# A change to a kernel

A Trainium2 kernel in raw Bass. Each change is traced through the code before it is run; then its result is given, and at the end why.

## The inputs

From the reference program:

~~~python
D_MODEL = 1024
BATCH = 1
SEQ = 512
DEPTH = 2
CHUNK = 64
N_MIXERS = 3
ROPE_THETA = 10000.0
NORM_EPS = 1e-6
D_FF = 2816
FFN_RES = 0.5
A_HEADS = 16
A_KV_HEADS = 2
A_HEAD_DIM = 64
A_WINDOW = 128
A_WIN_CHUNKS = A_WINDOW // CHUNK
B_HEADS = 16
B_Q_LORA = 384
B_KV_LORA = 256
B_NOPE = 64
B_ROPE = 32
B_V = 64
Q_BLOCK = 128
C_HEADS = 16
C_HEAD_DIM = 64
C_PREV_CHUNKS = 8
C_REL_CLIP = 128
N_A = len(range(0, DEPTH, N_MIXERS))
N_B = len(range(1, DEPTH, N_MIXERS))
N_C = len(range(2, DEPTH, N_MIXERS))
kernel_name = "hybrid_chunk_causal_swa_mla_relbias_macaron"
_drawn_inputs = setup_inputs
def setup_inputs(seed: int = 0) -> dict:
    key = jax.random.key(seed)
    ks = iter(jax.random.split(key, 32))
    f32 = jnp.float32
    def dense(shape, fan_in):
        return jax.random.normal(next(ks), shape, f32) * (fan_in ** -0.5)
    def gain(shape):
        return jnp.ones(shape, f32) + 0.05 * jax.random.normal(next(ks), shape, f32)
    x = jax.random.normal(next(ks), (BATCH, SEQ, D_MODEL), f32)
    return {
        "x": x,
        "ffn1_norm": gain((DEPTH, D_MODEL)),
        "ffn1_w_gate_up": dense((DEPTH, D_MODEL, 2 * D_FF), D_MODEL),
        "ffn1_w_down": dense((DEPTH, D_FF, D_MODEL), D_FF),
        "mix_norm": gain((DEPTH, D_MODEL)),
        "ffn2_norm": gain((DEPTH, D_MODEL)),
        "ffn2_w_gate_up": dense((DEPTH, D_MODEL, 2 * D_FF), D_MODEL),
        "ffn2_w_down": dense((DEPTH, D_FF, D_MODEL), D_FF),
        "a_w_in": dense((N_A, D_MODEL, (A_HEADS + 2 * A_KV_HEADS) * A_HEAD_DIM), D_MODEL),
        "a_sinks": 0.5 * jax.random.normal(next(ks), (N_A, A_HEADS), f32),
        "a_w_out": dense((N_A, A_HEADS * A_HEAD_DIM, D_MODEL), A_HEADS * A_HEAD_DIM),
        "b_w_in": dense((N_B, D_MODEL, B_Q_LORA + B_KV_LORA + B_ROPE), D_MODEL),
        "b_q_norm": gain((N_B, B_Q_LORA)),
        "b_kv_norm": gain((N_B, B_KV_LORA)),
        "b_w_q_up": dense((N_B, B_Q_LORA, B_HEADS * (B_NOPE + B_ROPE)), B_Q_LORA),
        "b_w_kv_up": dense((N_B, B_KV_LORA, B_HEADS * (B_NOPE + B_V)), B_KV_LORA),
        "b_w_out": dense((N_B, B_HEADS * B_V, D_MODEL), B_HEADS * B_V),
        "c_w_in": dense((N_C, D_MODEL, 3 * C_HEADS * C_HEAD_DIM), D_MODEL),
        "c_rel_bias": 0.5 * jax.random.normal(next(ks), (N_C, 2 * C_REL_CLIP + 1, C_HEADS), f32),
        "c_w_out": dense((N_C, C_HEADS * C_HEAD_DIM, D_MODEL), C_HEADS * C_HEAD_DIM),
        "final_norm": gain((D_MODEL,)),
    }
def setup_inputs(seed=0):
    import zlib
    import numpy as np
    out = dict(_drawn_inputs(seed))
    spreads = {}
    factors = {'mix_norm': 3.292, 'a_sinks': 64.0, 'b_q_norm': 8.0, 'b_kv_norm': 6.095}
    for name, (base, spread) in spreads.items():
        noise = np.random.default_rng([zlib.crc32(name.encode()), seed]).standard_normal(out[name].shape)
        drawn = base * np.exp(spread * noise) if base else spread * noise
        out[name] = __import__('jax').numpy.asarray(drawn.astype(out[name].dtype))
    for name, factor in factors.items():
        out[name] = (out[name] * factor).astype(out[name].dtype)
    return out
~~~

## The kernel

This version passes the check below. Parts that the changes do not touch are left out, as marked.

~~~python
from contextlib import ExitStack
import numpy as np
import concourse.bass as bass
from concourse import mybir
F32 = mybir.dt.float32
F32R = mybir.dt.float32r
ALU = mybir.AluOpType
ACT = mybir.ActivationFunctionType
AX = mybir.AxisListType
P = 128
D = 1024
S = 512
F = 2816
KD = D // P
TT = S // P
LAYERS = 2
EPS = 1e-6
CHUNK = 64
NC = S // CHUNK
HD = 64
# ... lines 21 to 24 left out
KQ, KKV = 384 // P, 256 // P
KV_HEADS = 4
KV_COLS = KV_HEADS * 2 * HD
# ... lines 28 to 31 left out
SLOTS = 4
AHEAD = 3
WARM = 24
HN = S // 2
PAIRED = 4
# ... lines 37 to 39 left out
FFNS = 2 * LAYERS
def ffn_units():
    def gate(a, b):
# ... lines 43 to 46 left out
UNITS = ffn_units()
NU = len(UNITS)
DOWN_END = [max(u for u, k in enumerate(UNITS) if k[:2] == ("D", g)) for g in range(2)]
UNIT_OF = {k[1]: u for u, k in enumerate(UNITS) if k[0] == "G"}
PERM = [(j % 2) * PAIRED + j // 2 for j in range(KD)]
FA, FB, FU, FC, FD, FE = range(6)
D_B21, D_B22, D_B11, T_1, T_3, T_2, T_4 = range(7)
P_X = {1: D_B11, 2: D_B21, 3: D_B22, 4: T_4, 5: T_1, 6: T_2, 7: T_3}
P_W = {1: (0, 0), 2: (0, 1), 6: (1, 0), 4: (2, 0), 7: (3, 0), 3: (3, 1)}
P_FILL = {1: FA, 2: FA, 6: FB, 5: FU, 4: FC, 3: FD, 7: FE}
def fill_count(f, kind, u):
    if u < 2:
        at = {FA: 0, FU: 1, FC: 2}[kind] if u == 0 else {FU: 3, FA: 4, FB: 5, FE: 6, FC: 9, FD: 10}[kind]
    elif kind in (FU, FA):
        at = (7 if kind == FU else 8) if u == 2 else 6 * u - (6 if kind == FU else 4)
    else:
        at = 6 * u - 1 + {FB: 0, FE: 2, FC: 4, FD: 5}[kind]
        if u == NU - 1 and kind != FB:
            at -= 1 if kind == FE else 2
    return (6 * NU - 3) * f + at + 1
# ... lines 67 to 72 left out
def product_count(f, q, u):
    return len(PRODUCTS) * f + PRODUCTS[q, u] + 1
# ... lines 75 to 83 left out
def silu_order():
    out = []
    for u in range(2, NU):
        if u > 2 and UNITS[u - 2][0] == "G":
            out.append((u - 2, 1))
        if UNITS[u - 1][0] == "G":
            out.append((u - 1, 0))
    return out + [(NU - 2, 1), (NU - 1, 0), (NU - 1, 1)]
SILU = {k: i for i, k in enumerate(silu_order())}
# ... lines 93 to 98 stand in the diff
    for f in range(FFNS):
        for u in range(1, NU):
            out[f, u] = met[where(f, u)]
            met[where(f, u)] += 1
    return out
CHAIN_TURN = turns(CHAIN, lambda f, u: (NU * f + u) % CHAIN)
SINGLE_TURN = turns(SINGLE, lambda f, u: u % SINGLE)
def chain_count(f, u, steps):
    return 16 * (3 * CHAIN_TURN[f, u] + steps)
# ... lines 108 to 113 left out
def combined():
    out = {}
    for q in range(2 * PAIRED):
        u = UNIT_OF[2 * q + 1] + 2
# ... lines 118 to 123 stand in the diff
    out = {u: [] for u in range(NU + 1)}
    for t in range(STD_AT, TILES):
        out[min(max(UNIT_OF[t] + 2, DOWN_END[1] + 1), NU)].append(t)
    return out
# ... lines 128 to 132 left out
def weight_blocks():
    down = [(LAST, P)] * KD
    first = down + [(KD, P)] * (2 + PAIRS) + [(KD, P)] * KD
# ... lines 136 to 140 left out
SEG_AT = [sum(len(seg) for seg in SEGMENTS[:i]) for i in range(FFNS + 1)]
N_LAST = SEG_AT[FFNS - 1]
def segment(n):
    return max(i for i in range(FFNS) if SEG_AT[i] <= n)
def slot(n):
    return (n - SEG_AT[segment(n)]) % SLOTS
# ... lines 147 to 191 left out
def kv_raw(w, slot):
    return w[:, slot, :, :].rearrange("p k m -> p (k m)")
# ... lines 194 to 200 left out
def slab(w, h, n):
    if n < N_LAST + SLOTS:
        return kv_raw(w, slot(n))
    i = 2 * (n - N_LAST - SLOTS)
    return h[:, i:i + 2, :].rearrange("p a s -> p (a s)")
def build(nc, x, gains, weights, a_sinks, consts, out):
    (ffn1_gu, ffn1_d, ffn1_e, ffn2_gu, ffn2_d, ffn2_e, a_in, a_out, b_in, b_qup, b_kvup, b_out, ffn_rows) = weights
    units_gu, units_d = [ffn1_gu[0], ffn2_gu[0], ffn1_gu[1], ffn2_gu[1]], [ffn1_d[0], ffn2_d[0], ffn1_d[1], ffn2_d[1]]
    with ExitStack() as ctx:
        def sb(name, shape, dt=F32):
            return ctx.enter_context(nc.sbuf_tensor(name, shape, dt))
        def sem(name):
            return ctx.enter_context(nc.semaphore(name))
        xT = sb("xT", [P, KD, S])
        BIG = KD * S
        MIX = 7 * PAIRED * 2 * HN
        with ExitStack() as shared:
            def over(name, shape):
                return shared.enter_context(nc.sbuf_tensor(name, shape, F32))
# ... lines 220 to 224 left out
            x_f = over("x_f", [P, 2 * TT, S])
            m_q, r_kv = over("m_q", [P, S]), over("r_kv", [P, S])
            over("pad_y", [P, MIX - 3 * BIG - 2 * S])
        with ExitStack() as shared:
            shared.enter_context(nc.sbuf_tensor("pad_h", [P, MIX], F32))
            x_tok = shared.enter_context(nc.sbuf_tensor("x_tok", [P, TT, D], F32))
            g_rows = shared.enter_context(nc.sbuf_tensor("g_rows", [P, P], F32))
        h_all = sb("h_all", [P, 7 * PAIRED * 2 * HN], F32R)
        y_all = sb("y_all", [P, 7 * PAIRED * 2 * HN], F32R)
        w_all = sb("w_all", [P, SLOTS, 2, KD * P], F32R)
# ... lines 235 to 242 left out
        st = sb("st", [P, 6, TT])
# ... lines 244 to 246 left out
        sm = sb("sm", [P, 2, 6, TT])
        work = sb("work", [P, 14 * S + HN])
        def rows_of(v, at, a, b):
            return v[:, at:at + a * b].rearrange("p (a b) -> p a b", a=a)
        h_hi, h_lo = rows_of(h_all, 0, KD, S), rows_of(h_all, BIG, KD, S)
        lat_hi, lat_lo = (rows_of(h_all, 2 * BIG + i * (KQ + KKV) * S, KQ + KKV, S) for i in range(2))
        y_hi, y_lo = rows_of(y_all, 0, KD, S), rows_of(y_all, BIG, KD, S)
        early = y_all[:, 6 * PAIRED * 2 * HN:7 * PAIRED * 2 * HN].rearrange("p (q l n) -> p q l n", q=PAIRED, l=2)
        h_mix, y_mix = (v[:, :].rearrange("p (k q l n) -> p k q l n", k=7, q=PAIRED, l=2) for v in (h_all, y_all))
        w_hi, w_lo = (w_all[:, :, i, :].rearrange("p s (k m) -> p s k m", m=P) for i in range(2))
        w_raw = x_f[:, :, :].rearrange("p a s -> p (a s)").rearrange("p (s k m) -> p s k m", s=SLOTS, m=P)
        r_raw = r_all[:, 0:SLOTS, :].rearrange("p s (k m) -> p s k m", m=P)
        r_flat = r_all[:, :, :].rearrange("p a b -> p (a b)")
        tables = r_flat[:, 9 * S:12 * S]
# ... lines 261 to 264 left out
            v = work[:, at:at + size]
            return v.rearrange("p (a b) -> p a b", a=shape[0]) if len(shape) == 2 else v
        chain = [view(i * S, S) for i in range(CHAIN)]
# ... lines 268 to 273 stand in the diff
        z_0 = view(11 * S + HN, S)
        s_1, u_3 = view(11 * S + 3 * HN, HN), view(13 * S, HN)
        u_2 = [view(13 * S + (1 + i) * HN, HN) for i in range(2)]
# ... lines 277 to 292 left out
        bank = [ctx.enter_context(nc.psum_tensor(f"bank{i}", [P, S], F32)) for i in range(8)]
        MISC = bank[2]
# ... lines 295 to 311 left out
        chain_sum = [sem(f"chain_sum{i}") for i in range(CHAIN)]
        single_sum = [sem(f"single_sum{i}") for i in range(SINGLE)]
        x_in = [sem(f"x_in{q}") for q in range(4)]
        c_in = sem("c_in")
        t_in = sem("t_in")
# ... lines 317 to 322 left out
        misc_full = sem("misc_full")
        misc_free = sem("misc_free")
# ... lines 325 to 330 left out
        acc_done = sem("acc_done")
# ... lines 332 to 336 left out
        fill_lo = sem("fill_lo")
        prod_done = sem("prod_done")
        e_1 = sem("e_1")
# ... lines 340 to 347 left out
        early_lo = sem("early_lo")
# ... lines 349 to 357 left out
        direct_lo = sem("direct_lo")
        mixed_hi = sem("mixed_hi")
        mixed_lo = sem("mixed_lo")
        x_copied = sem("x_copied")
# ... lines 362 to 392 left out
        tok_x = sem("tok_x")
        tok_sq = sem("tok_sq")
        tok_mean = sem("tok_mean")
# ... lines 396 to 401 stand in the diff
            return w_all[:, i, low, at:at + P]
        def fill(f, kind, u):
            raw = plain[(u + 2) % 3]
            linked = chain[(NU * f + u) % CHAIN]
            if kind == FA:
                return w_all[:, 0, 0, :], w_all[:, 0, 1, :], raw[:, 0:2 * S]
# ... lines 408 to 436 left out
        def _(sp):
# ... lines 438 to 463 left out
            def load_plain(f, u):
                if u >= 3 or f > 0:
                    fe, ue = (f, u - 3) if u >= 3 else (f - 1, u - 3 + NU)
                    sp.wait_ge(fill_lo, fill_count(fe, FC, ue))
                    if ue > 0:
                        sp.wait_ge(chain_sum[(NU * fe + ue) % CHAIN], chain_count(fe, ue, 3))
                dst, in_ = plain[(u + 2) % 3], plain_in[(u + 2) % 3]
                sp.dma_start(dst[:, 0:2 * S], unit_source(f, u, slice(0, 2 * S))).then_inc(in_, 16)
                sp.dma_start(dst[:, 2 * S:3 * S], unit_source(f, u, slice(2 * S, 3 * S))).then_inc(in_, 16)
# ... lines 473 to 483 left out
                if u > 0:
                    load_single(f, u)
                    load_plain(f, u)
# ... lines 487 to 509 stand in the diff
                n = SEG_AT[f]
                if f == FFNS - 1:
# ... lines 512 to 522 stand in the diff
                for j in range(KD):
                    load(n + j, cols(w, PERM[j] * P, P))
                return n + KD
            n = ffn(0, ffn1_e[0], 0)
            for j, col in enumerate((HEADS * HD, (HEADS + 2) * HD)):
# ... lines 528 to 573 left out
        def _(pool):
# ... lines 575 to 583 left out
            def link(f, u, step):
# ... lines 585 to 593 left out
                part = ((2, 0, 1)[step])
# ... lines 595 to 646 left out
            for i in range(TT):
                pool.wait_ge(tok_mean, i + 1)
                g.tensor_tensor(st[:, 1, i:i + 1], st[:, 0, i:i + 1], mhalf[:, 0:1], ALU.pow).then_inc(pow_done, 1)
        @block.scalar
        def _(act):
# ... lines 652 to 655 left out
            act.dma_start(sink[:, :], a_sinks.partition_broadcast(P)).then_inc(t_in, 16)
            def high(n, end):
# ... lines 658 to 661 left out
                act.wait_ge(raw_in[slot(n)], BLOCK_LOADS[n])
                if i < SLOTS:
                    q, u = ((2, NU - 1), (6, NU - 1), (4, NU - 1), (3, NU - 1))[i]
                    act.wait_ge(prod_done, product_count(f, q, u))
                elif n < N_LAST:
                    act.wait_ge(pe_done, n - SLOTS + 1)
                sl = slot(n)
# ... lines 669 to 675 stand in the diff
                    last = a.activation(w_hi[:, sl, 0:k, 0:m], w_raw[:, sl, 0:k, 0:m], ACT.Copy)
                if m == QD:
                    last = a.activation(behind(w_hi, sl, k), exchanged(w_raw, sl, k), ACT.Copy)
                last.then_inc(hi_done, 1)
            def high_fill(f, kind, u):
                if u >= NU:
                    return
                hi, _, src = fill(f, kind, u)
                if kind in (FA, FC):
                    act.wait_ge(plain_in[(u + 2) % 3], unit_count(f, u))
                elif kind == FE:
                    act.wait_ge(single_sum[u % SINGLE], single_count(f, u))
                elif u == 0:
                    act.wait_ge(chain_in[NU * f % CHAIN], 16 * (NU * f // CHAIN + 1))
                else:
                    act.wait_ge(chain_sum[(NU * f + u) % CHAIN], chain_count(f, u, {FU: 1, FB: 2, FD: 3}[kind]))
                ahead = 1 if kind in (FA, FC) else 2
                if u >= ahead:
                    q = {FA: 2, FB: 6, FU: 5, FC: 4, FD: 3, FE: 7}[kind]
                    act.wait_ge(prod_done, product_count(f, q, u - (2 if kind == FU else 1)))
                elif f > 0:
                    i = {FA: 0, FB: 1, FU: 1 + u % 2, FC: 2, FD: 3, FE: 3}[kind]
                    act.wait_ge(pe_done, max(n for n in range(SEG_AT[f - 1], SEG_AT[f]) if slot(n) == i) + 1)
                a.activation(hi, src, ACT.Copy).then_inc(fill_hi, 1)
            def high_direct(dst, i, q):
                a.activation(dst[:, 0:3, q, 0, :], x_pair[i][:, 0:3, :], ACT.Copy).then_inc(direct_hi, 1)
            def high_early(i, k, q):
                if k > PAIRED:
                    act.wait_ge(prod_done, product_count((k - 1) // PAIRED - 1, 3, DOWN_END[1]))
# ... lines 705 to 711 stand in the diff
                    act.wait_ge(direct_lo, combine_count(f, q - 2, False))
                    act.wait_ge(early_lo, PAIRED * f + q - 1)
                    act.wait_ge(x_sums, 3 * combine_count(f, q - 2, False))
                at = 0 if j % 2 else 2
                dst = x_pair[q % 2 if f else q][:, at:at + 2, :].rearrange("p a b -> p (a b)")
                gain = (G_FFN1, G_FFN2, G_FFN1 + KD, G_FFN2 + KD)[f] + c
                a.activation(dst, src, ACT.Copy, scale=gT[:, gain:gain + 1]).then_inc(pair_in, 1)
            count = {"sq": 0, "add": 0, "tiles": 0}
            def squared(src, first):
                if first:
                    a.activation(acc[:, :], src, ACT.Square).then_inc(sq_done, 1)
                    return
                c = count["add"]
                if c > 1:
                    act.wait_ge(acc_done, c - 1)
                a.activation(sq[:, (c + 1) % 2, :], src, ACT.Square).then_inc(sq_done, 1)
                count["add"] += 1
            def gained_high(dst, src, gain, block, first):
                act.wait_ge(evac_done, block + 1)
                a.activation(dst, src, ACT.Copy, scale=gT[:, gain:gain + 1]).then_inc(hhi_done, 1)
# ... lines 732 to 738 left out
            def pairs_out(n, f, begun=0):
# ... lines 740 to 742 left out
                for j in range(KD):
# ... lines 744 to 750 left out
                    if j % 2:
                        act.wait_ge(pair_in, 2 * PAIRED * f + j + 1)
                        high_direct(h_mix, (j // 2) % 2, j // 2)
                        high_early((j // 2) % 2, PAIRED * f + j // 2 + 1, j // 2)
                    squared(xT[:, PERM[j], :], j == 0)
                high_fill(f, FU, 1)
            def begin(f):
# ... lines 758 to 770 stand in the diff
            def silu(f, u, half):
                buf = g_1 if half else g_0[u % 2]
                act.wait_ge(gr_done, half_count(f, u, half))
                a.activation(buf, buf, ACT.Silu).then_inc(silu_done, 1)
            def ffn(f):
                end = SEG_AT[f + 1]
                begin(f)
                for u in range(1, NU):
                    gate, before = UNITS[u][0] == "G", u > 1 and UNITS[u - 1][0] == "G"
# ... lines 780 to 784 left out
                    if gate:
                        act.wait_ge(prod_done, product_count(f, 1, u))
                        act.wait_ge(e_2, at)
                        a.activation(s_1, b[:, 0:HN], ACT.Copy).then_inc(e_1, 1)
# ... lines 789 to 832 left out
            def head_pair_out(p):
                act.wait_ge(o_full, p + 1)
                a.activation(y_hi[:, bass.ds(p % PAIRS, 1), :] if isinstance(p, int) else
                             y_hi[:, bass.ds(p - PAIRS, 1), :],
                             OB[:, :].rearrange("p (a s) -> p a s", a=1), ACT.Copy).then_inc(o_hi, 1)
# ... lines 838 to 840 left out
            for j in range(KD):
                act.wait_ge(x_full, j + 1)
                gained(0, j, XB[j % 5][:, :])
                if j % 2:
                    act.wait_ge(pair_in, j + 1)
                    high_direct(h_mix, j // 2, j // 2)
                    high_early(j // 2, j // 2 + 1, j // 2)
                if j == 1:
                    high_fill(0, FA, 0)
                if j == 3:
# ... lines 851 to 859 stand in the diff
            def raw(c):
                blk = block_a(n, c)
                act.wait_ge(pe_done, blk + 1)
                if c >= 2:
                    act.wait_ge(rot_done, c - 1)
                a.activation(raw_a[:, c % 2, :], bank[RING[blk][0]][:, :], ACT.Copy).then_inc(evac_done, 1)
# ... lines 866 to 876 left out
            for p in range(PAIRS + 1):
# ... lines 878 to 888 left out
                if p < PAIRS:
                    for e in range(2):
                        act.wait_ge(mx_ready, 2 * p + e + 1)
                        for i in range(TT):
                            a.activation(p_a[e][:, i * P:(i + 1) * P], SC[e][:, i * P:(i + 1) * P], ACT.Exp,
                                         bias=sm[:, e, 1, i:i + 1], scale=SCALE_A,
                                         accum_out=sm[:, e, 3, i:i + 1])
# ... lines 896 to 934 left out
            def exponentials(h):
                for b, tiles in enumerate(S_BANKS):
                    act.wait_ge(mx_ready, 2 * PAIRS + 3 * h + b + 1)
                    for i in tiles:
                        last = a.activation(p_b[h % 2][:, P_AT[i]:P_AT[i] + (i + 1) * P],
                                            SC[b][:, S_AT[i]:S_AT[i] + (i + 1) * P], ACT.Exp,
                                            bias=sm[:, 0, 1, i:i + 1], scale=SCALE_B,
                                            accum_out=sm[:, 0, 2, i:i + 1])
# ... lines 943 to 960 left out
            for i in range(TT):
                for half in range(2):
                    act.wait_ge(tok_x, 2 * i + half + 1)
                    a.activation(xg[:, half, :], x_final(i, half), ACT.Square, scale=D ** -0.5,
                                 accum_out=sm[:, half, 0, i:i + 1]).then_inc(tok_sq, 1)
            act.wait_ge(tok_out, 2 * TT)
            act.dma_start(out[0, S - P:S, S:D], o_stage[:, (TT - 1) * D + S:TT * D]).then_inc(y_out, 16)
        @block.vector
        def _(dve):
            v = nc.vector
            count = {"h": 0, "sq": 0, "add": 0, "stat": 0, "n": 0, "sstep": 0, "tok": 0}
            def low(n, end):
                if n >= end:
                    return
                k, m = BLOCKS[n]
# ... lines 976 to 982 stand in the diff
                                           kv_parted(w_hi, sl).bitcast(F32), ALU.subtract)
                else:
                    last = v.tensor_tensor(w_lo[:, sl, 0:k, 0:m], w_raw[:, sl, 0:k, 0:m],
                                           w_hi[:, sl, 0:k, 0:m].bitcast(F32), ALU.subtract)
                if m == QD:
                    last = v.tensor_tensor(behind(w_lo, sl, k), exchanged(w_raw, sl, k),
                                           behind(w_hi, sl, k).bitcast(F32), ALU.subtract)
                last.then_inc(split_done, 1)
            def low_fill(f, kind, u):
                if u >= NU:
                    return
                hi, lo, src = fill(f, kind, u)
# ... lines 995 to 1004 stand in the diff
                    dve.wait_ge(x_sums, 3 * k - 2)
                    v.scalar_tensor_tensor(d[:, 2, :], d[:, 0, :], -1.0, x[:, 1, :], ALU.mult, ALU.subtract
                                           ).then_inc(x_sums, 1)
# ... lines 1008 to 1011 left out
            def low_direct(dst, i, k, q):
                dve.wait_ge(direct_hi, k)
                v.tensor_tensor(dst[:, 0:3, q, 1, :], x_pair[i][:, 0:3, :], dst[:, 0:3, q, 0, :].bitcast(F32),
                                ALU.subtract).then_inc(direct_lo, 1)
            def low_early(i, k, q):
                dve.wait_ge(early_hi, k)
                v.tensor_tensor(early[:, q, 1, :], x_pair[i][:, 3, :], early[:, q, 0, :].bitcast(F32), ALU.subtract
# ... lines 1019 to 1025 stand in the diff
                return bank[RING[n][0]]
            def added(first):
                count["sq"] += 1
                if first:
                    return
                c = count["add"]
                dve.wait_ge(sq_done, count["sq"])
                if c > 0:
                    dve.wait_ge(acc_done, c)
                v.tensor_tensor(acc[:, :], acc[:, :], sq[:, (c + 1) % 2, :], ALU.add).then_inc(acc_done, 1)
                count["add"] += 1
            def gained_low(hi, lo, src, gain, first):
                c = count["h"]
                dve.wait_ge(hhi_done, c + 1)
                v.scalar_tensor_tensor(lo, src, gT[:, gain:gain + 1], hi.bitcast(F32),
                                       ALU.mult, ALU.subtract).then_inc(h_ready, 1)
                count["h"] += 1
                added(first)
# ... lines 1044 to 1052 stand in the diff
                v.tensor_tensor(st[:, 2, :], st[:, 1, :], st[:, 1, :], ALU.mult).then_inc(nstep, 1)
                refine()
                v.tensor_tensor(st[:, 3, :], st[:, 2, :], st[:, 0, :], ALU.mult).then_inc(nstep, 1)
                refine()
                v.tensor_scalar(st[:, 4, :], st[:, 3, :], -0.5, 1.5, ALU.mult, ALU.add).then_inc(nstep, 1)
                refine()
                v.tensor_tensor(st[:, 5, :], st[:, 4, :], st[:, 1, :], ALU.mult).then_inc(nstep, 1)
                refine()
                count["stat"] += 1
            def rms_spread(m, dst):
                dve.wait_ge(misc_full, m + 1)
                v.tensor_copy(dst[:, :], MISC[:, :]).then_inc(misc_free, 1)
                dve.wait_ge(misc_free, m + 1)
            def square(n, factor, gain, end):
                for j in range(KD):
                    low(n + j + AHEAD, end)
                    b = product(n + j)
                    v.scalar_tensor_tensor(xT[:, j, :], b[:, :], factor, xT[:, j, :],
                                           ALU.mult, ALU.add).then_inc(evac_done, 1)
# ... lines 1072 to 1075 left out
            def pairs_out(n, f, factor, begun=0):
# ... lines 1077 to 1079 left out
                for j in range(KD):
                    b = product(n + j)
                    v.scalar_tensor_tensor(xT[:, PERM[j], :], b[:, :], factor, xT[:, PERM[j], :],
                                           ALU.mult, ALU.add).then_inc(evac_done, 1)
# ... lines 1084 to 1090 left out
                    if j % 2:
                        pair_split(f, j // 2)
                        if j < KD - 1:
                            pair_mix(f, j // 2)
                added(False)
# ... lines 1096 to 1119 stand in the diff
            def pair_split(f, q):
                i = q % 2 if f else q
                dve.wait_ge(pair_in, 2 * k0(f, q))
                low_direct(h_mix, i, combine_count(f, q, False), q)
                low_early(i, k0(f, q), q)
            def pair_mix(f, q):
                k = combine_count(f, q, False)
                for step in range(3):
                    mix(q % 2 if f else q, k, step)
# ... lines 1129 to 1136 left out
            def x_added(c, half, src):
                at = xT[:, c, half * HN:(half + 1) * HN]
                return v.scalar_tensor_tensor(at, src, -0.5 if c < PAIRED else 0.5, at, ALU.mult, ALU.add)
# ... lines 1140 to 1173 left out
            def second_half(f, u):
                dve.wait_ge(sgr_done, len(SILU) * f + SILU[u, 1] + 1)
                dve.wait_ge(e_5, order_of(f, u) + 1)
                v.tensor_tensor(hid_half(UNITS[u][1], 1), c_22[u % 2], g_1, ALU.mult).then_inc(late_half, 1)
            def finish(f, u):
                dve.wait_ge(prod_done, product_count(f, 7, u))
                if UNITS[u][0] == "G":
                    dve.wait_ge(e_7, order_of(f, u) + 1)
                    dve.wait_ge(late_half, TILES * f + max(UNITS[u][1] - 1, 1))
                    v.tensor_tensor(c_22[u % 2], C_BANKS[u % 2][:, 0:HN], u_3, ALU.add).then_inc(e_5, 1)
                else:
                    x_added(UNITS[u][2] + PAIRED, 1, B_BANKS[u % 2][:, 0:HN]).then_inc(e_7, 1)
            def finish_late(f, u):
                dve.wait_ge(e_7, order_of(f, u) + 1)
                x_added(UNITS[u][2] + PAIRED, 1, C_BANKS[u % 2][:, 0:HN]).then_inc(e_5, 1)
            def ffn(f, m):
                end = SEG_AT[f + 1]
                begin(f, m)
                for u in range(1, NU):
                    gate = UNITS[u][0] == "G"
                    at = order_of(f, u)
                    b = B_BANKS[u % 2][:, 0:HN]
# ... lines 1196 to 1201 stand in the diff
                    if gate:
                        dve.wait_ge(prod_done, product_count(f, 2, u))
                        dve.wait_ge(e_1, at + 1)
                        if u > 2:
                            dve.wait_ge(e_4, at - 1)
                        elif f > 0:
                            dve.wait_ge(e_4, order_of(f, 1))
# ... lines 1209 to 1216 stand in the diff
                    if u == 1:
                        rms_spread(m + 1, r_x)
                        first_gate(f, m)
                    if gate:
                        normed_gate(f, u, 0, m)
                    if not gate:
                        dve.wait_ge(prod_done, product_count(f, 2, u))
                        dve.wait_ge(e_1, at + 1)
                        x_added(c0, 0, D_BANK[:, 0:HN]).then_inc(e_2, 1)
# ... lines 1226 to 1295 left out
            v.tensor_copy(gT[:, :], MISC[:, 0:G_ROWS]).then_inc(g_done, 1)
            for j in range(KD):
                dve.wait_ge(pair_in, j + 1)
                v.tensor_copy(xT[:, PERM[j], :], XB[j % 5][:, :]).then_inc(x_copied, 1)
                if j == 2:
                    low_fill(0, FA, 0)
                if j == 4:
                    low_fill(0, FU, 0)
                if j == 6:
                    low_fill(0, FC, 0)
# ... lines 1306 to 1313 stand in the diff
            def sine_a(c):
                dve.wait_ge(table_r, 2)
                dve.wait_ge(swap_in[c % 2], 64 * (c // 2 + 1))
                sw = swapped[c % 2][:, :]
                v.tensor_tensor(sw, sw, sin_a, ALU.mult).then_inc(sine_done, 1)
            def rotated(c):
# ... lines 1320 to 1322 left out
                v.tensor_tensor(q, q, swapped[c % 2][:, :], ALU.add).then_inc(rot_done, 1)
# ... lines 1324 to 1326 left out
            dve.wait_ge(t_in, 32)
            v.tensor_tensor(cos_a, cos_a, r_x[:, :], ALU.mult).then_inc(table_r, 1)
            v.tensor_tensor(sin_a, sin_a, r_x[:, :], ALU.mult).then_inc(table_r, 1)
# ... lines 1330 to 1332 left out
            v.tensor_tensor(vpad[:, CHUNK:CHUNK + S], b[:, :], r_x[:, :], ALU.mult).then_inc(evac_done, 1)
# ... lines 1334 to 1500 left out
        def _(pe):
            t = nc.tensor
            count = {"h": 0, "stat": 0, "acc": 0}
            def products(n, hi, lo, ready=None, base=0, part=None):
                k = BLOCKS[n][0]
                c0, c1 = part or (0, k)
# ... lines 1507 to 1512 left out
                for c in range(c0, c1):
                    if ready is not None:
                        pe.wait_ge(ready, base + c + 1)
                    wh, wl = w_hi[:, slot(n), c, :], w_lo[:, slot(n), c, :]
# ... lines 1517 to 1521 left out
            def product(f, q, u, part=(0, PAIRED)):
                gate = UNITS[u][0] == "G"
                at = order_of(f, u)
                x = h_mix if gate else y_mix
                if part[0] == 0:
                    pe.wait_ge(fill_lo, fill_count(f, P_FILL[q], u))
                    if q in (1, 5) and u == 2:
                        pe.wait_ge(late_half, TILES * f + 1)
                    elif q == 1 and u > 2:
                        pe.wait_ge(e_4, at - 1)
                    elif q == 2 and at > 0:
                        pe.wait_ge(e_2, at)
                    elif q == 5 and u > 2:
                        pe.wait_ge(e_3, at - 1)
                    elif q == 6:
                        pe.wait_ge(e_1, at + 1)
                    elif q == 7:
                        pe.wait_ge(e_6, at + 1)
                    elif q == 4:
                        pe.wait_ge(e_7, at + 1)
                    elif q == 3:
                        pe.wait_ge(e_5, at + 1)
                if q == 2:
                    b = D_BANK
                elif q in (3, 5):
                    b = C_BANKS[u % 2]
                else:
                    b = B_BANKS[u % 2]
                fresh = u == 1 or (not gate and UNITS[u - 1][0] == "G")
                for c in range(*part):
                    if fresh:
                        k = combine_count(f, c, False) if gate else combine_count(f, PAIRED * UNITS[u][1] + c, True)
                        if q in (1, 2, 3):
                            pe.wait_ge(direct_lo, k)
                        else:
                            pe.wait_ge(mixed_lo, k)
                    wh, wl = product_w(q, u, c, 0), product_w(q, u, c, 1)
                    xh, xl = x[:, P_X[q], c, 0, :], x[:, P_X[q], c, 1, :]
                    o = b[:, 0:HN]
                    on = q in (3, 4, 6, 7)
                    t.matmul(o, wh, xh, start=c == 0 and not on, stop=False, skip_group_check=on)
                    t.matmul(o, wh, xl, start=False, stop=False, skip_group_check=on)
# ... lines 1564 to 1610 stand in the diff
                    product(f, 2, u)
                    product(f, 4, u - 1)
                    product(f, 6, u)
                    product(f, 3, u - 1)
                    product(f, 5, u)
# ... lines 1616 to 1629 left out
            def sums(m, blocks):
                count["acc"] += blocks - 1
                pe.wait_ge(acc_done, count["acc"])
                if m:
                    pe.wait_ge(misc_free, m)
                for i in range(TT):
                    mm = t.matmul(MISC[:, i:i + 1], acc[:, i * P:(i + 1) * P], ones[:, 0:1],
                                  start=True, stop=True)
                mm.then_inc(misc_full, 1)
# ... lines 1639 to 1770 left out
            def key_pair(n, g, pair):
# ... lines 1772 to 1775 left out
                wh, wl = ([kv_weights(w, slot(n + g), 0, c)[:, pair * P:(pair + 1) * P] for c in range(KKV)]
# ... lines 1777 to 1784 left out
            def values(n, g, half):
                if g > 1:
                    pe.wait_ge(v_evac, 2 * (g - 2) + half + 1)
                wh, wl = ([kv_weights(w, slot(n + g), 1, c) for c in range(KKV)] for w in (w_hi, w_lo))
# ... lines 1789 to 1869 left out
            def token_part(i, half, c):
                rows, cols = slice(i * P, (i + 1) * P), slice(half * S, (half + 1) * S)
                b = TOK[2 * i + half][:, :]
                wh, wl = slab(w_hi, h_hi, n + c)[:, cols], slab(w_lo, h_lo, n + c)[:, cols]
# ... lines 1874 to 1921 left out
~~~

## The check

Each version is built for the chip and then run in the instruction-level simulator with its race detector on. The run must end, and the outputs must be finite and agree with the reference within bounds. A version can fail by a data race, a semaphore race, a deadlock, NaN or inf, wrong values, a read of memory that it has not written, or a refusal by the build. The simulator fills memory that was never written with NaN and refuses most reads of bytes that still belong to an earlier tile. The race detector takes semaphore waits and drains, with what follows from them, as order. Queue order serves between TensorE's matmuls and transposes, except in the row-tile case below; on another engine it does not order a compute instruction's write after an earlier compute instruction's read, whatever the distance. It also counts as data races, when nothing orders them, two engines on one PSUM bank and 32-partition quadrant, reads included; two matmuls from different row tiles of one tiling mode into one bank and quadrant; and two Pool instructions in which different Q7 cores both read or both write the same 16 partitions, the cores being counted from each operand's start partition. A wait on an engine's compute instruction covers its earlier compute instructions. Most reads of SBUF or PSUM bytes last written under another tensor's name are refused, padding included.

## Change 1, to the kernel above

~~~diff
--- before.py
+++ after.py
@@ -93,6 +93,7 @@
 def half_count(f, u, half):
     return len(HALVES) * f + HALVES[u, half] + 1
 CHAIN, SINGLE = 4, 3
+R_AT = (3, 0, 1, 2)
 A_21 = slice(3 * S, 4 * S)
 def turns(count, where):
     out, met = {}, [0] * count
@@ -118,6 +119,8 @@
         out[max(u, DOWN_END[0] + 1) if q >= PAIRED else u] = q
     return out
 COMBINED = combined()
+PLAIN_ORDER = [(c, up) for c in range(PAIRED) for up in (False, True)]
+PLAIN_START = [(0, False), (1, False), (0, True), (2, False), (1, True), (2, True), (3, False), (3, True)]
 def combine_count(f, q, hidden):
     return 3 * PAIRED * f + (PAIRED if hidden else 0) + q + 1
 def plain_tiles():
@@ -268,6 +271,8 @@
         x_pair = [view(4 * S + i * 2 * S, 4, HN) for i in range(2)]
         x_pair += [rows_of(x_f[:, 2 * i:2 * i + 2, :].rearrange("p a s -> p (a s)"), 0, 4, HN) for i in range(2)]
         x_sum = view(8 * S, 4, HN)
+        x_sum_2 = rows_of(x_f[:, 6:8, :].rearrange("p a s -> p (a s)"), 0, 4, HN)
+        square_out = [y_all[:, (6 + i) * D:(7 + i) * D] for i in range(TT)]
         g_0 = [view(10 * S + i * HN, HN) for i in range(2)]
         g_1 = view(11 * S, HN)
         c_22 = [view(11 * S + (1 + i) * HN, HN) for i in range(2)]
@@ -396,6 +401,8 @@
         tok_step = sem("tok_step")
         tok_out = sem("tok_out")
         block = ctx.enter_context(nc.Block())
+        def sum_of(k):
+            return x_sum_2 if k in (2, 4) else x_sum
         def product_w(q, u, c, low):
             i, j = (1 + u % 2, 1) if q == 5 else P_W[q]
             at = j * S + c * P
@@ -487,23 +494,25 @@
             def load(n, src):
                 f, i = segment(n), n - SEG_AT[segment(n)]
                 if n >= N_LAST and i < SLOTS:
-                    for u in (NU - 3, NU - 2, NU - 1):
-                        sp.wait_ge(chain_sum[(NU * f + u) % CHAIN], chain_count(f, u, 3))
-                    for kind, u in (((FC, NU - 2),), ((FC, NU - 2), (FA, NU - 1)), ((FC, NU - 1),), ((FC, NU - 3),))[i]:
-                        sp.wait_ge(fill_lo, fill_count(f, kind, u))
+                    kind, u = ((FD, NU - 3), (FD, NU - 2), (FE, NU - 1), (FD, NU - 1))[i]
+                    sp.wait_ge(fill_lo, fill_count(f, kind, u))
                 elif i < SLOTS:
                     sp.wait_ge(prod_done, product_count(f, 7, DOWN_END[1]))
                 else:
                     sp.wait_ge(split_done, n - SLOTS + 1)
                 k, m = BLOCKS[n]
-                w = r_raw if n >= N_LAST else w_raw
-                dst = kv_raw(w, slot(n)).rearrange("p (k m) -> p k m", k=KKV) if m == KV_COLS else w[:, slot(n), 0:k, 0:m]
+                if n >= N_LAST:
+                    dst = r_raw[:, R_AT[slot(n)], 0:k, 0:m]
+                elif m == KV_COLS:
+                    dst = kv_raw(w_raw, slot(n)).rearrange("p (k m) -> p k m", k=KKV)
+                else:
+                    dst = w_raw[:, slot(n), 0:k, 0:m]
                 sp.dma_start(dst, src).then_inc(raw_in[slot(n)], 16)
             def ffn(f, rows, part):
                 for u in range(NU):
                     load_unit(f, u)
                     if f == FFNS - 1 and u == 4:
-                        sp.wait_ge(acc_done, 6 * (KD - 1) + KKV - 1 + KQ - 1)
+                        sp.wait_ge(acc_done, 5 * (KD - 1) + KKV - 1 + KQ - 1)
                         sp.dma_start(sq[:, :, :].rearrange("p a s -> p (a s)"),
                                      gains[G_FIN:G_FIN + KD, :].rearrange("a b -> (a b)").partition_broadcast(P)
                                      ).then_inc(gain_in, 16)
@@ -512,11 +521,11 @@
                     for i in range(LAST):
                         load(n + i, rows[i * P:(i + 1) * P, :].rearrange("p (k m) -> p k m", k=KD))
                     return n + LAST
-                if part is not None:
-                    sp.wait_ge(fill_lo, fill_count(f, FE, NU - 1))
-                    sp.dma_start(tables[:, part * S:3 * S], consts[:, P + part * S:]).then_inc(t_in, 16)
                 for j in range(KD):
                     load(n + j, rows[PERM[j] if part is None else j].rearrange("p (k m) -> p k m", m=P))
+                    if part is not None and j == SLOTS - 1:
+                        sp.wait_ge(fill_lo, fill_count(f, FE, NU - 1))
+                        sp.dma_start(tables[:, part * S:3 * S], consts[:, P + part * S:]).then_inc(t_in, 16)
                 return n + KD
             load_x(0)
             def square(n, w):
@@ -669,7 +678,7 @@
                 if n >= N_LAST:
                     if i >= SLOTS:
                         act.wait_ge(prod_done, len(PRODUCTS) * FFNS)
-                    last = a.activation(slab(w_hi, h_hi, n), kv_raw(r_raw, sl), ACT.Copy)
+                    last = a.activation(slab(w_hi, h_hi, n), kv_raw(r_raw, R_AT[sl]), ACT.Copy)
                 elif m == KV_COLS:
                     last = a.activation(kv_parted(w_hi, sl), kv_interleaved(w_raw, sl), ACT.Copy)
                 else:
@@ -705,7 +714,7 @@
                 a.activation(early[:, q, 0, :], x_pair[i][:, 3, :], ACT.Copy).then_inc(early_hi, 1)
             def high_mixed(dst, k, q):
                 act.wait_ge(x_sums, 3 * k)
-                a.activation(dst[:, 3:7, q, 0, :], x_sum[:, :, :], ACT.Copy).then_inc(mixed_hi, 1)
+                a.activation(dst[:, 3:7, q, 0, :], sum_of(k)[:, :, :], ACT.Copy).then_inc(mixed_hi, 1)
             def gained(f, j, src):
                 c, q = PERM[j], j // 2
                 if q >= 2 and f > 0:
@@ -758,13 +767,22 @@
                 if f == 0:
                     high_fill(f, FU, 1)
                     high_fill(f, FA, 1)
-                    for q in range(PAIRED - 1):
+                    token_squares()
+                    for q in range(PAIRED):
+                        if q == 2:
+                            high_fill(f, FB, 1)
                         high_mixed(h_mix, combine_count(f, q, False), q)
-                high_mixed(h_mix, combine_count(f, PAIRED - 1, False), PAIRED - 1)
-                if f > 0:
+                else:
+                    high_mixed(h_mix, combine_count(f, PAIRED - 1, False), PAIRED - 1)
                     high_fill(f, FA, 1)
-                high_fill(f, FB, 1)
+                    high_fill(f, FB, 1)
                 high_fill(f, FE, 1)
+            def token_squares():
+                for q in range(4):
+                    act.wait_ge(x_in[q], 32 if q in (0, 2) else 16)
+                for i in range(TT):
+                    last = a.activation(square_out[i], x_tok[:, i, :], ACT.Square, accum_out=sm[:, 0, 0, i:i + 1])
+                last.then_inc(misc_full, 1)
             def hidden_high(f, t):
                 act.wait_ge(late_half, TILES * f + t + 1)
                 a.activation(y_hi[:, t - STD_AT, :], hid_tile(t), ACT.Copy).then_inc(hid_hi, 1)
@@ -851,9 +869,6 @@
                     high_fill(0, FU, 0)
                 if j == 5:
                     high_fill(0, FC, 0)
-            for j in range(KD):
-                act.wait_ge(x_copied, j + 1)
-                squared(xT[:, PERM[j], :], j == 0)
             end = SEG_AT[1]
             n = square(ffn(0), G_MIX, end=end)
             act.wait_ge(t_in, 32)
@@ -976,7 +991,7 @@
                 dve.wait_ge(hi_done, n + 1)
                 sl = slot(n)
                 if n >= N_LAST:
-                    last = v.tensor_tensor(slab(w_lo, h_lo, n), kv_raw(r_raw, sl), slab(w_hi, h_hi, n).bitcast(F32),
+                    last = v.tensor_tensor(slab(w_lo, h_lo, n), kv_raw(r_raw, R_AT[sl]), slab(w_hi, h_hi, n).bitcast(F32),
                                            ALU.subtract)
                 elif m == KV_COLS:
                     last = v.tensor_tensor(kv_parted(w_lo, sl), kv_interleaved(w_raw, sl),
@@ -995,10 +1010,12 @@
                 dve.wait_ge(fill_hi, fill_count(f, kind, u))
                 v.tensor_tensor(lo, src, hi.bitcast(F32), ALU.subtract).then_inc(fill_lo, 1)
             def mix(i, k, step):
-                x, d = x_pair[i], x_sum
+                x, d = x_pair[i], sum_of(k)
                 if step == 0:
-                    if k > 1:
+                    if k > PAIRED:
                         dve.wait_ge(mixed_lo, k - 1)
+                    elif k > 2:
+                        dve.wait_ge(mixed_lo, k - 2)
                     v.tensor_tensor(d[:, 0:2, :], x[:, 2:0:-1, :], x[:, 3:4, :].to_broadcast([P, 2, HN]), ALU.subtract
                                     ).then_inc(x_sums, 1)
                 elif step == 1:
@@ -1019,7 +1036,7 @@
                                 ).then_inc(early_lo, 1)
             def low_mixed(dst, k, q):
                 dve.wait_ge(mixed_hi, k)
-                v.tensor_tensor(dst[:, 3:7, q, 1, :], x_sum[:, :, :], dst[:, 3:7, q, 0, :].bitcast(F32),
+                v.tensor_tensor(dst[:, 3:7, q, 1, :], sum_of(k)[:, :, :], dst[:, 3:7, q, 0, :].bitcast(F32),
                                 ALU.subtract).then_inc(mixed_lo, 1)
             def product(n):
                 dve.wait_ge(pe_done, n + 1)
@@ -1044,9 +1061,9 @@
             def refine():
                 count["n"] += 1
                 dve.wait_ge(nstep, count["n"])
-            def rms_values(m, width, between=None):
+            def rms_values(m, width, between=None, total=MISC[:, 0:TT]):
                 dve.wait_ge(misc_full, m + 1)
-                v.tensor_scalar(st[:, 0, :], MISC[:, 0:TT], 1.0 / width, EPS, ALU.mult, ALU.add).then_inc(misc_free, 1)
+                v.tensor_scalar(st[:, 0, :], total, 1.0 / width, EPS, ALU.mult, ALU.add).then_inc(misc_free, 1)
                 if between is not None:
                     between()
                 dve.wait_ge(pow_done, count["stat"] + 1)
@@ -1096,24 +1113,28 @@
                 pair_mix(f, PAIRED - 1)
                 low_fill(f, FU, 1)
             def begin(f, m):
+                def mixed(q):
+                    low_mixed(h_mix, combine_count(f, q, False), q)
                 def first():
-                    if f > 0:
-                        low_mixed(h_mix, combine_count(f, PAIRED - 1, False), PAIRED - 1)
-                        low_fill(f, FA, 1)
-                    else:
-                        pair_mix(f, 1)
+                    mixed(PAIRED - 1)
+                    low_fill(f, FA, 1)
+                def first_sums():
+                    mixed(0)
+                    low_fill(f, FA, 1)
+                    pair_mix(f, 2)
+                    mixed(1)
                 if f == 0:
                     low_fill(f, FU, 1)
-                    low_fill(f, FA, 1)
                     pair_mix(f, 0)
-                    low_mixed(h_mix, combine_count(f, 0, False), 0)
-                rms_values(m, D, first)
-                if f == 0:
-                    for q in range(1, PAIRED):
-                        if q > 1:
-                            pair_mix(f, q)
-                        low_mixed(h_mix, combine_count(f, q, False), q)
-                low_fill(f, FB, 1)
+                    pair_mix(f, 1)
+                    rms_values(m, D, first_sums, sm[:, 0, 0, :])
+                    low_fill(f, FB, 1)
+                    mixed(2)
+                    pair_mix(f, 3)
+                    mixed(3)
+                else:
+                    rms_values(m, D, first)
+                    low_fill(f, FB, 1)
                 low_fill(f, FE, 1)
             def k0(f, q):
                 return PAIRED * f + q + 1
@@ -1196,6 +1217,10 @@
                     if u > 1:
                         finish(f, u - 1)
                         low_fill(f, FB, u)
+                    opening = not gate and UNITS[u - 1][0] == "G"
+                    if opening:
+                        dve.wait_ge(prod_done, product_count(f, 1, u))
+                        x_added(UNITS[u][2], 0, b).then_inc(e_1, 1)
                     low_fill(f, FU, u + 1)
                     if u > 1 and UNITS[u - 1][0] == "D":
                         finish_late(f, u - 1)
@@ -1209,8 +1234,9 @@
                         v.tensor_tensor(g_0[u % 2], D_BANK[:, 0:HN], s_1, ALU.add).then_inc(e_2, 1)
                     else:
                         c0 = UNITS[u][2]
-                        dve.wait_ge(prod_done, product_count(f, 1, u))
-                        x_added(c0, 0, b).then_inc(e_1, 1)
+                        if not opening:
+                            dve.wait_ge(prod_done, product_count(f, 1, u))
+                            x_added(c0, 0, b).then_inc(e_1, 1)
                     if u > 2 and UNITS[u - 2][0] == "G":
                         normed_silu(f, u - 2, 1)
                         second_half(f, u - 2)
@@ -1306,8 +1332,6 @@
                 if j >= 2 and j % 2 == 0:
                     pair_split(0, j // 2 - 1)
             pair_split(0, PAIRED - 1)
-            for k in range(KD):
-                added(k == 0)
             dve.wait_ge(ready0, 4)
             end = SEG_AT[1]
             n = square(ffn(0, 0), -0.5, G_MIX, end)
@@ -1564,47 +1588,47 @@
                     last = t.matmul(o, wl, xh, start=False, stop=c == PAIRED - 1, skip_group_check=on)
                 if part[1] == PAIRED:
                     last.then_inc(prod_done, 1)
-            def plain_tile(f, up):
+            def plain_pair(f, c, up):
                 b = (C_BANKS if up else B_BANKS)[0]
-                pe.wait_ge(fill_lo, fill_count(f, FU if up else FA, 0))
-                if up:
-                    pe.wait_ge(fill_lo, fill_count(f, FC, 0))
+                if c == 0:
+                    pe.wait_ge(fill_lo, fill_count(f, FU if up else FA, 0))
+                    if up:
+                        pe.wait_ge(fill_lo, fill_count(f, FC, 0))
                 places = ((1, 1), (2, 0)) if up else ((0, 0), (0, 1))
-                for c in range(PAIRED):
-                    if not up:
-                        pe.wait_ge(direct_lo, combine_count(f, c, False))
-                        pe.wait_ge(early_lo, PAIRED * f + c + 1)
-                    for e, (i, j) in enumerate(places):
-                        wh, wl = (w_all[:, i, low, j * S + c * P:j * S + (c + 1) * P] for low in range(2))
-                        for half in range(2):
-                            o = b[:, half * HN:(half + 1) * HN]
-                            if half and not e:
-                                xh, xl = early[:, c, 0, :], early[:, c, 1, :]
-                            else:
-                                d = D_B11 if not e else (D_B22 if half else D_B21)
-                                xh, xl = h_mix[:, d, c, 0, :], h_mix[:, d, c, 1, :]
-                            first, end = c == 0 and not e and not half, c == PAIRED - 1 and e == 1
-                            t.matmul(o, wh, xh, start=first, stop=False, skip_group_check=half == 1)
-                            t.matmul(o, wh, xl, start=False, stop=False, skip_group_check=half == 1)
-                            last = t.matmul(o, wl, xh, start=False, stop=end, skip_group_check=half == 1)
-                        if c == PAIRED - 1 and (e or up):
-                            last.then_inc(prod_done, 1)
+                if not up:
+                    pe.wait_ge(direct_lo, combine_count(f, c, False))
+                    pe.wait_ge(early_lo, PAIRED * f + c + 1)
+                for e, (i, j) in enumerate(places):
+                    wh, wl = (w_all[:, i, low, j * S + c * P:j * S + (c + 1) * P] for low in range(2))
+                    for half in range(2):
+                        o = b[:, half * HN:(half + 1) * HN]
+                        if half and not e:
+                            xh, xl = early[:, c, 0, :], early[:, c, 1, :]
+                        else:
+                            d = D_B11 if not e else (D_B22 if half else D_B21)
+                            xh, xl = h_mix[:, d, c, 0, :], h_mix[:, d, c, 1, :]
+                        first, end = c == 0 and not e and not half, c == PAIRED - 1 and e == 1
+                        t.matmul(o, wh, xh, start=first, stop=False, skip_group_check=half == 1)
+                        t.matmul(o, wh, xl, start=False, stop=False, skip_group_check=half == 1)
+                        last = t.matmul(o, wl, xh, start=False, stop=end, skip_group_check=half == 1)
+                    if c == PAIRED - 1 and (e or up):
+                        last.then_inc(prod_done, 1)
             def ffn(f, m, ready):
-                plain_tile(f, False)
-                if f > 0:
-                    sums(m, KD)
-                plain_tile(f, True)
+                for c, up in PLAIN_START if f == 0 else PLAIN_ORDER:
+                    if f > 0 and c == PAIRED - 1 and up:
+                        sums(m, KD)
+                    plain_pair(f, c, up)
                 if f > 0:
                     pe.wait_ge(evac_done, ready)
-                else:
-                    sums(m, KD)
                 product(f, 1, 1)
+                product(f, 2, 1)
                 if f > 0:
                     spread(m + 1)
-                product(f, 2, 1)
+                product(f, 6, 1, (0, 2))
                 if f == 0:
                     spread(m + 1)
-                for q in (6, 5, 7):
+                product(f, 6, 1, (2, PAIRED))
+                for q in (5, 7):
                     product(f, q, 1)
                 for u in range(2, NU):
                     product(f, 1, u)
~~~

### Trace

1. The hunks, in order.
 - New tables `R_AT`, `PLAIN_ORDER` and `PLAIN_START`.
 - `x_sum_2` on `x_f` rows 6:8; `square_out`, four blocks of `y_all`; `sum_of(k)`.
 - `load` waits on other fills for the last segment and uses the `r_raw` slot `R_AT`. The `acc_done` threshold falls from 6 to 5 times KD-1. The tables load moves after block 3.
 - ACT: `high` and `high_mixed` take the new operands. `begin(0)` gains `token_squares`, and the `squared` loop over xT goes.
 - DVE: `low`, `mix` and `low_mixed` take the new operands. `rms_values` gets `total`, `begin` is reordered, the first down unit evacuates earlier, and the `added` loop goes.
 - PE: `plain_tile` becomes `plain_pair`, `sums` goes for f=0, and products 2, 6 and the spread are reordered.

2. `R_AT` = (3,0,1,2). Segment slots 0..3 load r_raw rows 3,0,1,2, and both `high` and `low` read `R_AT[sl]`. The map is a permutation, so reuse after four blocks still follows `split_done >= n-3`. The four waits are FD(NU-3), FD(NU-2), FE(NU-1) and FD(NU-1). Which buffers each row covers rests on the `r_all` aliasing in left-out lines, so the printed lines show no conflict.

3. The `acc_done` threshold. The removed f=0 loop made one `first` and 7 adds. One set of KD-1 is gone, so 6 becomes 5. ACT drops eight `squared` and DVE eight `added`, and PE drops one `sums` with its `count["acc"]` of 7. The three counts agree.

4. misc_full. Formerly `sums(m, KD)` gave the one increment for f=0. Now `last.then_inc(misc_full, 1)` in `token_squares` gives it. The DVE wait `misc_full, m + 1` keeps its value. PE's next increment is `spread(m+1)`, which needs the DVE statistics that follow this wait. No two increments can trade places in meeting that wait.

5. Plain products. `PLAIN_START` holds each (c, up) once. c=0 comes first in each bank, so `start` is given once per bank. (3, False) precedes (3, True), so prod_done rises in the old order: one for the gate tile, then two for up. The FC wait is at c=0 of up, and PREAMBLE fills FA, FU and FC do not depend on these products. Banks `B_BANKS[0]` and `C_BANKS[0]` are separate groups, so interleaving them clears no other group's bits (the Trainium skill, PSUM: `first_mm` clears one bank).

6. Does `begin(0)` deadlock? ACT: FU1, FA1 (waits on plain product 2), squares, mixed 0 and 1, FB, mixed 2 and 3, FE. DVE: FU1, mix 0 (k=1), mix 1 (k=2), misc_full wait, mixed(0), FA, mix 2 (k=3), mixed(1), FB, mixed(2), mix 3 (k=4), mixed(3), FE. ACT mixed 0 needs x_sums 3 and mixed 1 needs 6, both posted before the misc_full wait. Mixed 2 needs 9, posted by mix 2. Mixed 3 needs 12, posted after mixed(2). fill_lo order is FU 3, FA 4, FB 5, FE 6, as in `fill_count`. No cycle appears.

7. Sum buffers. k=1 and 3 use `x_sum`, k=2 and 4 use `x_sum_2`. Step 0 waits mixed_lo 1 for k=3 and mixed_lo 2 for k=4, and DVE's mixed_lo follows mixed_hi, so both readers are covered. For k=5, `mixed_lo, 4` covers `x_sum`. That reuse is closed.

8. Where do the blocks of `y_all` lie? MIX = 7·4·2·256 = 14336 columns and BIG = 4096. The first overlay ends with `x_f` (4096 columns), `m_q` and `r_kv` (512 each), then `pad_y` of MIX - 3·BIG - 2·S = 1024. Filling y exactly gives x_f = 14336 - 1024 - 1024 - 4096 = 8192 to 12288. The tensors ahead of it are left out, but the pad formula leaves exactly 2·BIG before x_f. That also agrees with `y_hi` and `y_lo` at 0..8192 being live while `w_raw` is, and with `early` at 12288.
 - `x_pair[2]` = x_f rows 0:2 = y 8192..9216.
 - `x_pair[3]` = rows 2:4 = y 9216..10240.
 - `x_sum_2` = 11264..12288.
 - `x_tok` = 0..4096, `g_rows` = 4096..4224.

9. `square_out[i]` = `y_all[:, (6+i)*1024:(7+i)*1024]`: i=0 6144..7168, i=1 7168..8192, i=2 8192..9216, i=3 9216..10240. Blocks 0 and 1 are free. Do blocks 2 and 3 meet live data? They are exactly `x_pair[2]` and `x_pair[3]`, written by ACT in `gained` for q=2 and q=3 (`x_pair[q % 2 if f else q]`).

10. Is that data dead by then? `token_squares` follows `high_fill(f, FA, 1)`, which waits on plain product (2,0), and PE waited there for all direct_lo and early_lo. The split reads are therefore finished. `pair_mix(f, 2)`, however, runs in `first_sums`, called as `between` after `dve.wait_ge(misc_full, m + 1)`, and the last square posts that increment. Its step 0 reads `x[:, 2:0:-1, :]` and `x[:, 3:4, :]` of `x_pair[2]`, which now holds the squares of token tile 2. `pair_mix(f, 3)` later reads tile 3's squares.

11. Is it a race? The wait puts the square writes before the DVE reads, so there is order, and the wrong one. ACT's Square output went through the name `y_all`, while `x_pair[2]` is read through `x_f`. The check refuses most reads of bytes last written under another tensor's name. Without that refusal the mixed operands would be squares and the values wrong.

12. Remaining places. `accum_out=sm[:, 0, 0, i:i + 1]` fills four columns, and `sm[:, 0, 0, :]` is [P,4] like `st[:, 0, :]`; width D is applied there. `x_tok` at 0..4096 is only read again, under its own name. The early down evacuation with `opening` runs product 1 once either way. PE product 6 split (0,2),(2,4) posts once, at the second part, before 5 and 7, as before.

13. Weighing. Counts, semaphores and queue orders close. The overlap of `square_out[2]` with `x_pair[2]` is met on every schedule, at DVE's step 0 of the third mix in the first FFN. The forecast is a refused read of bytes last written as `y_all`. The remaining doubt is the left-out head of the overlay, which the pad arithmetic fixes fairly firmly.

Verdict before the run: it reads memory that it has not written, or goes out of bounds (chance of passing: 10 in 100).

### Result

The version read memory that it had not written, or went out of bounds.

~~~text
RuntimeError: Attempt to read data for sbuf tensor x_f (id: 14) accessed memory that's potentially conflicting with
  - y_all (line 214, 
~~~

## Trying a fix

Steps 9 to 11 already found this fault. The refused read is of `x_f`; the line with `y_all`, which names line 214, is cut before any byte range. `square_out[2]` and `square_out[3]` must leave `x_pair[2]` and `x_pair[3]`; `x_tok` itself can take the squares.

~~~diff
--- before.py
+++ after.py
@@ -273,5 +273,5 @@
         x_sum = view(8 * S, 4, HN)
         x_sum_2 = rows_of(x_f[:, 6:8, :].rearrange("p a s -> p (a s)"), 0, 4, HN)
-        square_out = [y_all[:, (6 + i) * D:(7 + i) * D] for i in range(TT)]
+        square_out = [x_tok[:, i, :] for i in range(TT)]
         g_0 = [view(10 * S + i * HN, HN) for i in range(2)]
         g_1 = view(11 * S, HN)
~~~

Each square now overwrites only its own input, so both pairs stay intact until the third and fourth mixes, and nothing is written as `y_all`. ACT has waited for all eight `x_full` counts before `token_squares`, which likely covers every TensorE read of `x_tok`. The risks are a left-out later reader of `x_tok` and an ordering fault in the reordered start that the refusal hid. Sizes and semaphore counts do not move, so a pass is more likely than not. Chance of passing: 76 in 100.

The patched version passed the check.

The pass confirms that the refusal came from where the squares land, and that nothing after the squares needs the old contents of `x_tok`, which each square itself still reads before it overwrites them; the patched version was not run on a chip. The patch cures the fault and gives up only the original `x_tok`. The forecast's "nothing is written as `y_all`" is too wide: `early[:, q, 0, :]` still is; no square is. That `x_full` covers every TensorE read guessed at left-out lines.

## Why change 1 failed

The rule is the check's: most reads of bytes last written under another tensor's name are refused.

Before the change the squares went to `acc` and `sq`, so nothing printed wrote over the two pairs between `gained` and their mixes.

By the code, the order also puts the squares before the reads, so a chip would mix squares and give wrong values (not run).

The trace in hindsight. The forecast was right. Step 8's placement of `x_f`, with steps 9 and 10, decided it. Step 8 rested on the left-out head of the overlay; the message confirms that `x_f` and `y_all` overlap, though not the offsets, and the pass of the patched version, in which only the squares' place moved, fits them. Step 2 left the `r_all` aliasing open, step 10 relied on the unprinted `PRODUCTS`, and step 4 on an unprinted `spread`. The patched version keeps those lines, so under the check they hold. Step 9's "Blocks 0 and 1 are free" also rests on the left-out head of the overlay; neither run settles it, because the patched version no longer writes there.

To carry over. When a change adds a throwaway output into a shared buffer, compute its columns against every tensor overlaid there, and check whether any of that data is still read after the new write.
